# A change to a kernel

A Trainium2 kernel in raw Bass. Each change is traced through the code before it is run; then its result is given, and at the end why.

## The inputs

From the reference program:

~~~python
D_MODEL = 2048
BATCH = 1
SEQ = 256
DEPTH = 1
CHUNK = 64
Q_BLOCK = 128
FOX_HEADS = 8
FOX_HEAD_DIM = 128
FOX_WIDTH = FOX_HEADS * FOX_HEAD_DIM
HG_HEADS = 8
HG_KEY_DIM = 128
HG_VAL_DIM = 128
HG_KW = HG_HEADS * HG_KEY_DIM
HG_VW = HG_HEADS * HG_VAL_DIM
PEER_HEADS = 8
PEER_NKEYS = 128
PEER_EXPERTS = PEER_NKEYS * PEER_NKEYS
PEER_DKEY = 256
PEER_HALF = PEER_DKEY // 2
PEER_TOPK = 16
PEER_TOK_BLOCK = 128
EPS = 1e-6
SPLIT_SIZES = (FOX_WIDTH, FOX_WIDTH, FOX_WIDTH, FOX_HEADS,
               HG_KW, HG_KW, HG_VW, HG_VW,
               D_MODEL, D_MODEL)
N_IN = sum(SPLIT_SIZES)
kernel_name = "fox_hgrn2_peer_gated_hybrid"
_drawn_inputs = setup_inputs
def setup_inputs(seed: int = 0) -> dict:
    key = jax.random.key(seed)
    ks = jax.random.split(key, 16)
    f32 = jnp.float32
    nrm = lambda k, shape, s: (jax.random.normal(k, shape, f32) * s)
    return {
        "x": nrm(ks[0], (BATCH, SEQ, D_MODEL), 1.0),
        "norm1_g": 1.0 + nrm(ks[1], (DEPTH, D_MODEL), 0.02),
        "w_in": nrm(ks[2], (DEPTH, D_MODEL, N_IN), D_MODEL ** -0.5),
        "fox_f_bias": 2.0 + nrm(ks[3], (DEPTH, FOX_HEADS), 0.1),
        "hg_lb_logits": nrm(ks[4], (DEPTH + 1, HG_KW), 0.1),
        "hg_norm_g": 1.0 + nrm(ks[5], (DEPTH, HG_VW), 0.02),
        "w_a_up": nrm(ks[6], (DEPTH, FOX_WIDTH, D_MODEL), FOX_WIDTH ** -0.5),
        "w_b_up": nrm(ks[7], (DEPTH, HG_VW, D_MODEL), HG_VW ** -0.5),
        "w_o": nrm(ks[8], (DEPTH, D_MODEL, D_MODEL), D_MODEL ** -0.5),
        "norm2_g": 1.0 + nrm(ks[9], (DEPTH, D_MODEL), 0.02),
        "peer_wq": nrm(ks[10], (DEPTH, D_MODEL, PEER_HEADS * PEER_DKEY), D_MODEL ** -0.5),
        "peer_keys": nrm(ks[11], (DEPTH, PEER_HEADS, 2, PEER_NKEYS, PEER_HALF), PEER_HALF ** -0.5),
        "peer_u": nrm(ks[12], (DEPTH, PEER_EXPERTS, D_MODEL), D_MODEL ** -0.5),
        "peer_v": nrm(ks[13], (DEPTH, PEER_EXPERTS, D_MODEL), (PEER_HEADS * PEER_TOPK) ** -0.5),
        "norm_f_g": 1.0 + nrm(ks[14], (D_MODEL,), 0.02),
    }
def setup_inputs(seed=0):
    import zlib
    import numpy as np
    out = dict(_drawn_inputs(seed))
    spreads = {}
    factors = {'norm1_g': 4.518,
     'fox_f_bias': 3.882,
     'hg_lb_logits': 8.0,
     'hg_norm_g': 21.357,
     'norm2_g': 64.0,
     'norm_f_g': 7.763}
    for name, (base, spread) in spreads.items():
        noise = np.random.default_rng([zlib.crc32(name.encode()), seed]).standard_normal(out[name].shape)
        drawn = base * np.exp(spread * noise) if base else spread * noise
        out[name] = __import__('jax').numpy.asarray(drawn.astype(out[name].dtype))
    for name, factor in factors.items():
        out[name] = (out[name] * factor).astype(out[name].dtype)
    return out
~~~

## The kernel

This version passes the check below. Parts that the changes do not touch are left out, as marked.

~~~python
import numpy as np
import concourse.bass as bass
from concourse import mybir
from contextlib import ExitStack
P = 128
S = 256
NT = S // P
D = 2048
KD = D // P
H = 8
HW = H * P
GW = 512
# ... lines 13 to 15 left out
TOPK = 16
NSEL = H * TOPK
# ... lines 18 to 22 left out
COL_GB = COL_GA + D
G_HQF, G_HIG, G_FQK, G_FV, G_GA, G_AUP, G_GB, G_WO, G_WQ, G_END = 0, 4, 8, 12, 14, 18, 22, 30, 34, 38
UK = 4
def units_of(g):
    narrow = G_AUP <= g < G_GB or (G_GB <= g < G_WO and (g - G_GB) % 2)
    return (HW if narrow else D) // P // UK
UNIT0 = [sum(units_of(i) for i in range(g)) for g in range(G_END + 1)]
LEVELS = 8
MASKED = LEVELS - 1
SLOTS = 8
# ... lines 33 to 38 stand in the diff
VHALF = (slice(0, 768), slice(768, DW))
VPIECES = (((0, 512), (512, 768)), ((768, 1024), (1024, DW)))
BLOCKS = P
BATCHES = P // SC
CRING = 5
RAWS = 3
PIECES = 4
SPREAD_FROM, SPREAD_TWICE = 35, 57
IJ_GROUP = 45
# ... lines 48 to 62 left out
    uses += [(f"score{n}", n % 2) for n in range(4)]
    return uses
USES = scratch_uses()
def half_of(name):
    return dict(USES)[name]
def use_number(name):
    half, count = half_of(name), 0
    for other, h in USES:
        count += h == half
# ... lines 72 to 78 stand in the diff
    return range(min(BATCHES, first), min(BATCHES, first + (g >= SPREAD_FROM) + (g >= SPREAD_TWICE)))
def parts(g):
    first = 3 + g + (g + 3) // 4
    return range(min(56, first), min(56, first + 1 + (g % 4 == 0)))
def maker(n):
    return "dve" if n % PLACES == 7 else "act" if n % PLACES == 3 else "pool"
def halves(a, size):
    blocks = a.rearrange("p (n u h) -> p n u h", u=2, h=size // 2)
    return blocks[:, :, 0, :], blocks[:, :, 1, :]
class Chain:
    def __init__(self, engine, sem):
        self.engine, self.sem, self.n, self.turn = engine, sem, 0, 0
    def link(self, instruction):
        self.n += 1
        instruction.then_inc(self.sem, 1)
        self.engine.wait_ge(self.sem, self.n + self.turn)
# ... lines 95 to 99 left out
def build(nc, x, norm1_g, w_in, fox_f_bias, hg_lb_logits, hg_norm_g, w_a_up, w_b_up, w_o, norm2_g,
# ... lines 101 to 112 left out
    u_rows = peer_u.rearrange("l e d -> (l e) d")
    ctx = ExitStack()
    with ctx:
        def sb(name, shape, dt=fp32):
            return ctx.enter_context(nc.sbuf_tensor(name, shape, dt))
        def sem(name):
            return ctx.enter_context(nc.semaphore(name))
        ident = sb("ident", [P, P])
        fox_mask = sb("fox_mask", [P, S])
# ... lines 122 to 131 left out
        gsum = sb("gsum", [P, 2, H])
        KB = 256
        arena_at = (nc.sbuf_base + 31) // 32 * 32
        sb("arena", [P, 202 * KB])
        def at(name, kib, shape, dt=fp32):
            return nc.alloc_sbuf_tensor_at(name, [P, *shape], dt, offset=arena_at + int(kib * 1024))
        X = at("X", 0, [NT, D])
        hT_hi = at("hT_hi", 16, [KD, S], f32r)
        hT_lo = at("hT_lo", 32, [KD, S], f32r)
# ... lines 141 to 147 stand in the diff
        N1 = at("N1", 112, [NT, D])
        ob_hi = at("ob_hi", 112, [H, S], f32r)
        ob_lo = at("ob_lo", 120, [H, S], f32r)
        Z2 = at("Z2", 128, [16 * S])
        h2T_lo = at("h2T_lo", 128, [KD, S], f32r)
        ya_hi = at("ya_hi", 128, [H, S], f32r)
        ya_lo = at("ya_lo", 136, [H, S], f32r)
        V1 = at("V1", 144, [NT * HW])
        T1 = at("T1", 152, [16 * S])
        T2 = at("T2", 168, [16 * S])
        A2 = at("A2", 184, [3 * HW])
        masks = at("masks", 196, [LEVELS, P])
        weight_of1 = at("weight_of1", 32, [P, P])
        weight_of = [[at(f"weight_of0_{q}", kib, [P // PIECES, P]) for q, kib in enumerate((16, 128, 144, 168))],
                     [weight_of1[:, q * P // PIECES:(q + 1) * P // PIECES, :] for q in range(PIECES)]]
        v_raw = [at(f"v_raw{n}", kib, [DW]) for n, kib in enumerate((112, 117.5, 105))]
        v_hi, v_lo = at("v_hi", 184, [2, DW], f32r), at("v_lo", 160, [DW], f32r)
        e_hi, e_lo = at("e_hi", 97, [2, NT, 2 * P], f32r), at("e_lo", 101, [2, NT, 2 * P], f32r)
        gain_f = at("gain_f", 16, [D])
        starts = [at(f"starts{n}", kib, [CW]) for n, kib in enumerate((123, 125.5, 195, 197.5, 165.5))]
        ff_room = at("ff_room", 200, [2 * KB])
        room = [0]
        def carve(name, *shape, dt=fp32):
# ... lines 171 to 177 stand in the diff
        spot = [0]
        def spare(name, *shape, dt=fp32):
            lo, spot[0] = spot[0], spot[0] + int(np.prod(shape)) * 4
            assert spot[0] <= 12 * 1024
            return nc.alloc_sbuf_tensor_at(name, [P, *shape], dt, offset=arena_at + 184 * 1024 + lo)
        topv, topf, topi = spare("topv", 16, TOPK), spare("topf", 16, TOPK), spare("topi", 16, TOPK, dt=u32)
        best = spare("best", NT, NSEL)
        expert = at("expert", 200, [NT, NSEL], u32)
        bpos, bposf, rest = spare("bpos", 3, NSEL, dt=u32), spare("bposf", 3, NSEL), spare("rest", 2 * P)
        ij = spare("ij", NT, 2, NSEL)
        q_hg, k_hg = Z1[:, 0:8 * S], Z1[:, 8 * S:16 * S]
        o_hg = Z1[:, 0:8 * S].rearrange("p (t f) -> p t f", t=NT)
        hg_v, hg_gate = N1[:, :, 0:HW], N1[:, :, HW:D]
        fqT = Z2[:, 0:8 * S].rearrange("p (h s) -> p h s", h=H)
        fkT = Z2[:, 8 * S:16 * S].rearrange("p (h s) -> p h s", h=H)
        pqT = T2[:, D:2 * D].rearrange("p (a u s) -> p a u s", a=2, s=S)
# ... lines 194 to 197 left out
        gain1 = T1[:, 0:D]
# ... lines 199 to 203 left out
        gain2 = T1[:, 0:D]
        cand, hot = at("cand", 196, [2 * S]), at("hot", 198, [2 * S])
# ... lines 206 to 212 left out
        acc = ctx.enter_context(nc.psum_tensor("acc", [P, 2, 2 * GW], fp32))
# ... lines 214 to 217 left out
        unit_done, group_done = sem("unit_done"), sem("group_done")
# ... lines 219 to 223 left out
        r_ready, h2_ready = sem("r_ready"), sem("h2_ready")
# ... lines 225 to 232 left out
        ff_in, ff_abs, ff_exp = sem("ff_in"), sem("ff_abs"), sem("ff_exp")
        ff_log, c_ready, attn_ready, q_scaled = sem("ff_log"), sem("c_ready"), sem("attn_ready"), sem("q_scaled")
        fv_ready, gain_free, hg_gain_in = sem("fv_ready"), sem("gain_free"), sem("hg_gain_in")
        o_ready, ob_ready, ob_hi_ready, ob_split = sem("o_ready"), sem("ob_ready"), sem("ob_hi_ready"), sem("ob_split")
        logit_ready, exp_ready, p_ready = sem("logit_ready"), sem("exp_ready"), sem("p_ready")
        pT_ready, ya_in, ya_hi_ready, ya_split = sem("pT_ready"), sem("ya_in"), sem("ya_hi_ready"), sem("ya_split")
        ga_ready, gb_ready, gb_used = sem("ga_ready"), sem("gb_ready"), sem("gb_used")
        merged_hi, merged_split = sem("merged_hi"), sem("merged_split")
        keys_in, gain2_in, gain_f_in, keys_copied, q_copied = sem("keys_in"), sem("gain2_in"), sem("gain_f_in"), sem("keys_copied"), sem("q_copied")
# ... lines 242 to 249 stand in the diff
        a_dist, a_ready, b_hot_ready, hot_used, scattered = (
            sem("a_dist"), [sem("a_ready0"), sem("a_ready1_pool"), sem("a_ready1_dve"), sem("a_ready1_act")], sem("b_hot_ready"), sem("hot_used"), sem("scattered"))
        start_landed = [sem(f"start_landed{j}") for j in range(CRING)]
        x_added = sem("x_added")
        v_landed = [sem(f"v_landed{j}") for j in range(RAWS)]
        e_hi_ready, e_ready, v_hi_ready, v_ready, v_used = (
            sem("e_hi_ready"), sem("e_ready"), sem("v_hi_ready"), sem("v_ready"), sem("v_used"))
        y_summed, y_ready, out_done = sem("y_summed"), sem("y_ready"), sem("out_done")
        block = ctx.enter_context(nc.Block())
        @block.sync
        def _(sp):
# ... lines 261 to 290 left out
            load_loop(G_WQ, 4, wq_d, 0)
# ... lines 292 to 303 left out
            for n in range(2 * NT):
                t, cols = n // 2, slice(n % 2 * D // 2, (n % 2 + 1) * D // 2)
# ... lines 306 to 309 left out
        def _(pool):
# ... lines 311 to 314 left out
            steps.link(g.memset(fox_mask[:, :], 0.0))
            g.affine_select(out=ident[:, :], in_=ident[:, :], compare_op=ALU.not_equal, fill=1.0, base=0,
                            pattern=[[-1, P]], channel_multiplier=1).then_inc(consts_ready, 1)
            steps.link(g.affine_select(out=fox_mask[:, P:S], in_=fox_mask[:, P:S], compare_op=ALU.is_ge,
# ... lines 319 to 350 left out
                else:
                    last = g.tensor_copy(e_up, b_up)
                last.then_inc(diff_ready, 1)
            pool.wait_ge(gain_free, 1)
            pool.dma_start(hg_gain, hg_norm_g.partition_broadcast(P).rearrange("q l f -> q (l f)")
                           ).then_inc(hg_gain_in, 16)
            pool.wait_ge(ya_split, 2)
            pool.dma_start(keys_sb, keys_d).then_inc(keys_in, 16)
# ... lines 359 to 384 stand in the diff
                if maker(n) == "pool":
                    pool.wait_ge(hot_used, 2 + BATCHES + n - PLACES + 1)
                    pool.sem_inc(granted, 1)
                    for c in range(SC):
                        last = g.tensor_scalar(hot_a1[n % PLACES][:, c, :], iota_p, ijT[:, 1, 0, n * SC + c:n * SC + c + 1],
                                               None, ALU.is_equal)
                    last.then_inc(a_ready[1], 1)
            pool.wait_ge(h_used, 2)
            for s in range(NT * NSEL):
                if s == NSEL:
# ... lines 395 to 402 left out
                pool.indirect_dma_start(starts[s % CRING][:, :], None, v_gather[:, :],
                                        bass.IndirectOffsetOnAxis(ap=expert[:, s // NSEL, s % NSEL:s % NSEL + 1], axis=0)
                                        ).then_inc(start_landed[s % CRING], 16)
        @block.scalar
        def _(act):
            a = nc.scalar
            def hi(g, m, i=0, per=0):
# ... lines 410 to 413 left out
                a.activation(w_hi[:, m % 2, :, :], raw[:, m % 2, :, :], ACT.Copy).then_inc(hi_ready, 1)
# ... lines 415 to 418 left out
            a.activation(N1[:, 1, :], X[:, 1, :], ACT.Square, accum_out=stat[:, 0, 1:2]).then_inc(squared, 1)
# ... lines 420 to 422 left out
            def split_hi(name, to, ready):
                half = half_of(name)
                act.wait_ge(scr_ready[half], use_number(name))
                a.activation(to, scr[:, half, :].rearrange("p (k s) -> p k s", k=to.shape[1]),
                             ACT.Copy).then_inc(ready, 1)
# ... lines 428 to 434 left out
            a.activation(wff_hi[:, :, :], wff[:, :, :], ACT.Copy).then_inc(wff_hi_ready, 1)
# ... lines 436 to 481 left out
            def exps(pair):
                for n in range(4 * pair, 4 * pair + 4):
# ... lines 484 to 487 left out
                    a.activation(p, p, ACT.Exp, bias=fstat[:, 0, n:n + 1],
                                 accum_out=fstat[:, 1, n:n + 1]).then_inc(exp_ready, 1)
            def gate_a(n):
                act.wait_ge(group_done, G_GA + n + 1)
                a.activation(T1[:, n * 2 * GW:(n + 1) * 2 * GW], acc[:, n % 2, :], ACT.Sigmoid).then_inc(ga_ready, 1)
# ... lines 493 to 502 left out
            def hi_ya(n):
                act.wait_ge(ya_in, n + 1)
                a.activation(ya_hi[:, 4 * n:4 * n + 4, :], yaT[:, 4 * n:4 * n + 4, :], ACT.Copy).then_inc(ya_hi_ready, 1)
# ... lines 506 to 518 left out
            for n, t in enumerate((1, 0)):
                split_hi(f"ob{t}", ob_hi[:, :, t * P:(t + 1) * P], ob_hi_ready)
            hi(G_GB, 3)
            for n in range(4):
# ... lines 523 to 525 left out
                act.wait_ge(group_done, G_GB + 2 * n + 1)
                act.wait_ge(gb_used, 1 + n)
                a.activation(T2[:, 0:2 * GW], acc[:, 0, :], ACT.Sigmoid).then_inc(gb_ready, 1)
                act.wait_ge(gb_ready, n + 1)
                act.sem_inc(acc_free[0], 1)
            def hi_merged(n):
                act.wait_ge(gb_used, 2 + n)
                a.activation(hT_hi[:, 4 * n:4 * n + 4, :], merged[:, 4 * n:4 * n + 4, :], ACT.Copy
# ... lines 534 to 542 left out
            def square_x(n):
                act.wait_ge(normed, 4 + n + 1)
                for t in range(NT):
                    done = 1 + NT * n + t
                    act.wait_ge(squared, done)
                    a.activation(squares[:, done % 4, :], X[:, t, n * GW:(n + 1) * GW], ACT.Square,
                                 accum_out=stat[:, 5, 4 * t + n:4 * t + n + 1]).then_inc(squared, 1)
# ... lines 550 to 558 left out
            hi(G_WQ, 3)
            act.wait_ge(mean_ready, 3)
            a.activation(stat[:, 2, 0:NT], stat[:, 1, 0:NT], ACT.Sqrt).then_inc(root_ready, 1)
            hi(G_WQ + 1, 0)
            hi(G_WQ + 1, 1)
            act.wait_ge(r_ready, 1)
            for t in range(NT):
                a.activation(N1[:, t, :], N1[:, t, :], ACT.Copy, scale=stat[:, 3, t:t + 1]).then_inc(h2_ready, 1)
            hi(G_WQ + 1, 2)
            hi(G_WQ + 1, 3)
            with act.Fori(0, 2) as i:
                for m in range(4):
                    hi(G_WQ + 2, m, i, 4)
            def rows_to_psum(t):
                act.wait_ge(h2_ready, NT)
# ... lines 574 to 595 stand in the diff
                tokens = slice(n * SC, (n + 1) * SC)
                if t:
                    a.activation(weight_of1[:, :, tokens].rearrange("p a s -> p s a"), src, ACT.Copy
                                 ).then_inc(scattered, 1)
                    return
                for q in range(PIECES):
                    w = P // PIECES
                    to = weight_of[t][q][:, :, tokens].rearrange("p a s -> p s a")
                    last = a.activation(to, src[:, :, q * w:(q + 1) * w], ACT.Copy)
# ... lines 605 to 611 left out
                for c in range(SC):
                    last = a.activation(to[:, c, :], iota_p, ACT.Abs, scale=-1.0,
                                        bias=ijT[:, t, 0, n * SC + c:n * SC + c + 1])
                last.then_inc(a_dist, 1)
                made[0] += 1
                act.wait_ge(a_dist, made[0])
                a.activation(to, to, ACT.Relu, scale=-1.0, bias=1.0).then_inc(a_ready[3 if t else 0], 1)
            made = [0]
            rows_to_psum(0)
# ... lines 621 to 627 stand in the diff
                    act.wait_ge(ij_ready, 1)
                    hot_first(0, 0)
                for n in spread(i):
                    if n + 1 < BATCHES:
                        hot_first(0, n + 1)
                    scatter_out(0, n)
                if i == AHEAD_FROM:
                    act.wait_ge(ij_ready, 2)
                if AHEAD_FROM <= i < AHEAD_FROM + PLACES:
# ... lines 637 to 643 left out
            def high_e(pair):
# ... lines 645 to 647 left out
                for t in range(NT):
                    last = a.activation(e_hi[:, pair % 2, t, :],
                                        weight_of[t][q][:, at0:at0 + 2, :].rearrange("p a s -> p (a s)"), ACT.Copy)
                last.then_inc(e_hi_ready, 1)
            high_e(0)
            for n in range(BLOCKS):
# ... lines 654 to 656 left out
                a.activation(v_hi[:, n % 2, :], v_raw[n % RAWS][:, :], ACT.Copy).then_inc(v_hi_ready, 1)
                if n % 2 and n + 1 < BLOCKS:
                    high_e((n + 1) // 2)
            junk = weight_of[1][0][:, :, :].rearrange("p a s -> p (a s)")[:, 0:D]
            for n in range(NT):
                act.wait_ge(y_summed, n + 1)
                a.activation(junk, X[:, n, :], ACT.Square, accum_out=stat[:, 0, n:n + 1]).then_inc(squared, 1)
# ... lines 664 to 667 left out
        def _(dve):
# ... lines 669 to 675 left out
            def lo(g, m):
                dve.wait_ge(hi_ready, UNIT0[g] + m + 1)
                v.tensor_tensor(w_lo[:, m % 2, :, :], raw[:, m % 2, :, :], w_hi[:, m % 2, :, :].bitcast(fp32),
                                ALU.subtract).then_inc(lo_ready, 1)
# ... lines 680 to 682 left out
            def inverse_root(n, width, count):
                m, root, r, s = (stat[:, k, 0:n] for k in (1, 2, 3, 4))
                v.tensor_scalar(m, stat[:, 0, 0:n], 1.0 / width, EPS, ALU.mult, ALU.add).then_inc(mean_ready, 1)
                dve.wait_ge(root_ready, count)
                link(v.reciprocal(r, root))
                link(v.tensor_tensor(s, r, r, ALU.mult))
                link(v.tensor_tensor(s, s, m, ALU.mult))
                link(v.tensor_scalar(s, s, -0.5, 1.5, ALU.mult, ALU.add))
                link(v.tensor_tensor(r, r, s, ALU.mult))
# ... lines 692 to 704 left out
            link(v.scalar_tensor_tensor(out=N1[:, 0, :], in0=X[:, 0, :], scalar=1.0, in1=X[:, 0, :],
                                        op0=ALU.mult, op1=ALU.mult, accum_out=stat[:, 0, 0:1]))
            dve.wait_ge(squared, 1)
            inverse_root(NT, D, 1)
            dve.wait_ge(x_in[1], 16)
            dve.wait_ge(gain1_in, 16)
            for part in range(2):
                cols = slice(part * D // 2, (part + 1) * D // 2)
                for t in range(NT):
                    v.scalar_tensor_tensor(out=N1[:, t, cols], in0=X[:, t, cols], scalar=stat[:, 3, t:t + 1],
                                           in1=gain1[:, cols], op0=ALU.mult, op1=ALU.mult).then_inc(normed, 1)
# ... lines 716 to 725 left out
            link(v.tensor_tensor(lb[:, 2, :], lb[:, 0, :], lb[:, 1, :], ALU.add))
            link(v.reciprocal(lb[:, 2, :], lb[:, 2, :]))
            link(v.tensor_tensor(lb[:, 0, :], lb[:, 0, :], lb[:, 2, :], ALU.mult))
            link(v.tensor_scalar(lb[:, 1, :], lb[:, 0, :], -1.0, 1.0, ALU.mult, ALU.add))
            def copy_group(g, to):
                dve.wait_ge(group_done, g + 1)
                src = acc[:, g % 2, :]
# ... lines 733 to 740 left out
            def hig(n):
                copy_group(G_HIG + n, N1[:, :, n * GW:(n + 1) * GW])
# ... lines 743 to 767 left out
            for h in range(H):
                last = v.tensor_scalar(f[:, h * S:(h + 1) * S], k_hg[:, h * S:(h + 1) * S], lb[:, 1, h:h + 1],
                                       lb[:, 0, h:h + 1], ALU.mult, ALU.add)
# ... lines 771 to 775 left out
            v.tensor_scalar(k_hg, f, -1.0, 1.0, ALU.mult, ALU.add).then_inc(k_ready, 1)
# ... lines 777 to 779 left out
            link(v.tensor_tensor_scan(b_chunk, reset, b_tile, 0.0, ALU.mult, ALU.add))
# ... lines 781 to 784 left out
            v.tensor_tensor(bt[:, :, 1, :], bc[:, :, 1, :], bc[:, :, 0, CH - 1:CH].to_broadcast([P, 2 * H, CH]),
                            ALU.add).then_inc(b_ready, 1)
# ... lines 787 to 794 left out
            def times(lv):
# ... lines 796 to 798 left out
                v.tensor_tensor(e_lo, e_lo, k_lo, ALU.mult)
                v.tensor_tensor(e_up, e_up, q_up, ALU.mult).then_inc(level_ready, 1)
# ... lines 801 to 843 left out
            v.tensor_scalar(Z2[:, 0:8 * S], Z2[:, 0:8 * S], SCALE, None, ALU.mult).then_inc(q_scaled, 1)
            half = scratch("forget")
            v.tensor_scalar(ff[:, 0, :], scr[0:H, half, 0:S], ff_bias[:, 0:1], None, ALU.add).then_inc(ff_in, 1)
# ... lines 847 to 854 left out
            link(v.tensor_tensor_scan(ff[:, 1, :], ff[:, 0, :], ff[:, 2, :], 0.0, ALU.mult, ALU.add))
            v.tensor_scalar(neg_c, ff[:, 1, :], -1.0, None, ALU.mult).then_inc(c_ready, 1)
# ... lines 857 to 876 left out
            def shift(pair):
# ... lines 878 to 880 left out
                for b in range(2):
                    h = 2 * pair + b
                    src = scr[:, half, b * GW:b * GW + 384]
                    for t in range(NT):
                        n, at0, width = 2 * h + t, (0, P)[t], (t + 1) * P
                        link(v.scalar_tensor_tensor(out=prob[:, b, at0:at0 + width], in0=src[:, at0:at0 + width],
                                                    scalar=c_tok[:, t, h:h + 1], in1=fox_mask[:, S - width:S],
                                                    op0=ALU.add, op1=ALU.add))
# ... lines 889 to 891 left out
            def normalize(pair):
                for b in range(2):
# ... lines 894 to 896 left out
                    for t in range(NT):
                        n, at0, width = 2 * h + t, (0, P)[t], (t + 1) * P
                        last = v.tensor_scalar(prob[:, b, at0:at0 + width], prob[:, b, at0:at0 + width],
                                               fstat[:, 2, n:n + 1], None, ALU.mult)
# ... lines 901 to 946 left out
            def times_ya(n):
                dve.wait_ge(group_done, G_AUP + n + 1)
                dve.wait_ge(ga_ready, n + 1)
                part = T1[:, n * 2 * GW:(n + 1) * 2 * GW]
                v.tensor_tensor(part, part, acc[:, n % 2, :], ALU.mult).then_inc(acc_free[n % 2], 1)
# ... lines 952 to 954 left out
            link(v.tensor_tensor(sq, o_flat, o_flat, ALU.mult))
            lo(G_AUP + 1, 1)
            times_ya(0)
            link(v.tensor_reduce(stat[:, 0, :], sq.rearrange("p (u n) -> p u n", n=P), AX.X, ALU.add))
# ... lines 959 to 962 left out
            link(v.tensor_tensor(o_heads, o_heads, stat[:, 3, :].unsqueeze(2).to_broadcast([P, 16, P]), ALU.mult))
            lo(G_AUP + 3, 0)
            dve.wait_ge(hg_gain_in, 16)
            link(v.tensor_tensor(o_hg, o_hg, hg_gain.unsqueeze(1).to_broadcast([P, NT, HW]), ALU.mult))
# ... lines 967 to 969 left out
            v.tensor_tensor(o_hg, o_hg, hg_gate, ALU.mult).then_inc(ob_ready, 1)
# ... lines 971 to 974 left out
            for n, t in enumerate((1, 0)):
# ... lines 976 to 984 left out
            def add_yb(n):
                dve.wait_ge(group_done, G_GB + 2 * n + 2)
# ... lines 987 to 989 left out
                part = T1[:, n * 2 * GW:(n + 1) * 2 * GW]
                link(v.tensor_tensor(gated, T2[:, 0:2 * GW], acc[:, 1, :], ALU.mult))
                dve.sem_inc(acc_free[1], 1)
                v.tensor_tensor(part, part, gated, ALU.add).then_inc(gb_used, 1)
# ... lines 994 to 1019 left out
            def add_residual(n):
                dve.wait_ge(group_done, G_WO + n + 1)
                cols = slice(n * GW, (n + 1) * GW)
                part = X[:, :, cols]
                link(v.tensor_tensor(part, part, acc[:, n % 2, :].rearrange("p (t n) -> p t n", t=NT), ALU.add))
                dve.sem_inc(acc_free[n % 2], 1)
                dve.wait_ge(gain2_in, 16)
                v.tensor_tensor(N1[:, :, cols], part, gain2[:, cols].unsqueeze(1).to_broadcast([P, NT, GW]),
                                ALU.mult).then_inc(normed, 1)
# ... lines 1029 to 1036 left out
            lo(G_WQ, 0)
            lo(G_WQ, 1)
            add_residual(3)
            lo(G_WQ, 2)
            lo_h(3, True)
            lo(G_WQ, 3)
            dve.wait_ge(squared, 1 + 4 * NT)
            link(v.tensor_reduce(stat[:, 0, 0:NT], stat[:, 5, 0:4 * NT].rearrange("p (t n) -> p t n", t=NT),
                                 AX.X, ALU.add))
            inverse_root(NT, D, 3)
# ... lines 1047 to 1054 left out
            def top_keys(t, u):
                top16(topv[:, u, :], scores[t][:, u, :], topi[:, u, :])
            def select_part(t, pair, part):
                us, hs = slice(4 * pair, 4 * pair + 4), slice(2 * pair, 2 * pair + 2)
                ks = slice(2 * pair * TOPK, 2 * (pair + 1) * TOPK)
                tv = topv[:, us, :].rearrange("p (h c) k -> p h c k", c=2)
                tf = topf[:, us, :].rearrange("p (h c) k -> p h c k", c=2)
                if part < 4:
                    top_keys(t, 4 * pair + part)
                if part == 4:
                    link(v.tensor_copy(topf[:, us, :], topi[:, us, :]))
                    cands = cand.rearrange("p (h i j) -> p h i j", i=TOPK, j=TOPK)
                    link(v.tensor_tensor(cands, tv[:, :, 0, :].unsqueeze(3).to_broadcast([P, 2, TOPK, TOPK]),
                                         tv[:, :, 1, :].unsqueeze(2).to_broadcast([P, 2, TOPK, TOPK]), ALU.add))
                if part in (4, 5):
                    h = part - 4
                    kh = slice((2 * pair + h) * TOPK, (2 * pair + h + 1) * TOPK)
                    top16(best[:, t, kh], cand[:, h * S:(h + 1) * S], bpos[:, 0, kh])
                if part == 6:
                    v.tensor_scalar(bpos[:, 1, ks], bpos[:, 0, ks], 4, None, ALU.logical_shift_right)
                    link(v.tensor_scalar(bpos[:, 2, ks], bpos[:, 0, ks], TOPK - 1, None, ALU.bitwise_and))
                    link(v.tensor_copy(bposf[:, 0:2, ks], bpos[:, 1:3, ks]))
                if part in (6, 7):
                    c = part - 6
                    hots = hot.rearrange("p (m i) -> p m i", i=TOPK)
                    hot4 = hot.rearrange("p (h m i) -> p h m i", m=TOPK, i=TOPK)
                    link(v.tensor_tensor(hots, bposf[:, c, ks].unsqueeze(2).to_broadcast([P, 2 * TOPK, TOPK]),
                                         iota16[:, :].unsqueeze(1).to_broadcast([P, 2 * TOPK, TOPK]), ALU.is_equal))
                    link(v.tensor_tensor(hot4, hot4, tf[:, :, c, :].unsqueeze(2).to_broadcast([P, 2, TOPK, TOPK]),
                                         ALU.mult))
                    link(v.tensor_reduce(ij[:, t, c, ks], hots, AX.X, ALU.add))
                if part == 7:
                    link(v.scalar_tensor_tensor(out=bposf[:, 2, ks], in0=ij[:, t, 0, ks], scalar=float(P),
                                                in1=ij[:, t, 1, ks], op0=ALU.mult, op1=ALU.add))
                    v.tensor_copy(expert[:, t, ks], bposf[:, 2, ks]).then_inc(expert_ready, 1)
            def later_part(n):
                pairs = n // 8 + 1
                select_part(pairs // 4, pairs % 4, n % 8)
            def copy_q(n):
                copy_group(G_WQ + n, T2[:, D + n % 2 * 2 * GW:D + (n % 2 + 1) * 2 * GW])
                copied(G_WQ + n)
                dve.sem_inc(q_copied, 1)
            def copy_scores(n):
                half = scratch(f"score{n}")
                for t in range(NT):
                    link(v.tensor_scalar(scores[t][:, 4 * n:4 * n + 4, :],
# ... lines 1101 to 1120 stand in the diff
            copy_scores(3)
            later_part(2)
            def hot_second(t, n):
                dve.wait_ge(hot_used, t * BATCHES + 1 + n)
                for c in range(SC):
                    token = slice(n * SC + c, n * SC + c + 1)
                    last = v.tensor_scalar(hot_b[:, n % 2, c, :], iota_p, ijT[:, t, 1, token], gateT[:, t, token],
                                           ALU.is_equal, ALU.mult)
                last.then_inc(b_hot_ready, 1)
            def hot_first(n):
                dve.wait_ge(hot_used, 2 + BATCHES + n - PLACES + 1)
# ... lines 1132 to 1150 stand in the diff
                dve.wait_ge(gate_exp, t + 1)
# ... lines 1152 to 1164 stand in the diff
                dve.wait_ge(ij_landed, t + 1)
                v.tensor_copy(ijT[:, t, :, :], scr[:, 0, 0:2 * P].rearrange("p (c s) -> p c s", c=2)
                              ).then_inc(ij_ready, 1)
                dve.wait_ge(ij_ready, t + 1)
            def copy_gate(t):
# ... lines 1170 to 1179 stand in the diff
                            later_part(n)
                if i == GROUPS // 2 - 1:
                    copy_ij(0)
                if i == GROUPS // 2 + 1:
                    weights(0)
                    dve.sem_inc(h_used, 1)
                if i == GROUPS // 2 + 2:
                    copy_gate(0)
                if i == IJ_GROUP:
# ... lines 1189 to 1206 left out
            def add_start(s):
                t, k = s // NSEL, s % NSEL
# ... lines 1209 to 1211 left out
                v.scalar_tensor_tensor(out=X[:, t, 0:CW], in0=starts[s % CRING][:, :], scalar=weight[:, t, k:k + 1],
                                       in1=X[:, t, 0:CW], op0=ALU.mult, op1=ALU.add).then_inc(x_added, 1)
            low_e(0)
            for n in range(BLOCKS):
                dve.wait_ge(v_hi_ready, n + 1)
                for c, cols in enumerate(VHALF):
# ... lines 1218 to 1224 left out
            dve.wait_ge(x_added, NT * NSEL)
            y = [acc[:, :, :].rearrange("p a n -> p (a n)"), scr[:, :, :].rearrange("p a n -> p (a n)")]
            dve.wait_ge(v_used, 2 * BLOCKS)
            for t in range(NT):
                v.tensor_tensor(X[:, t, CW:D], y[t][:, 0:DW], X[:, t, CW:D], ALU.add).then_inc(y_summed, 1)
            dve.wait_ge(squared, 1 + 4 * NT + NT)
            inverse_root(NT, D, 4)
            dve.wait_ge(gain_f_in, 16)
            for n in range(2 * NT):
                t, cols = n // 2, slice(n % 2 * D // 2, (n % 2 + 1) * D // 2)
                v.scalar_tensor_tensor(out=X[:, t, cols], in0=X[:, t, cols], scalar=stat[:, 3, t:t + 1],
                                       in1=gain_f[:, cols], op0=ALU.mult, op1=ALU.mult).then_inc(y_ready, 1)
        @block.tensor
        def _(pe):
# ... lines 1239 to 1245 left out
            def transposed_unit(g, m, src, i=0, per=0):
# ... lines 1247 to 1251 left out
                for k in range(UK):
                    kk = m * UK + k
                    for f in range(FB):
                        to, cols = acc[:, g % 2, f * S:(f + 1) * S], slice(f * P, (f + 1) * P)
# ... lines 1256 to 1262 left out
            def natural_unit(g, m, src, i=0, per=0):
# ... lines 1264 to 1268 left out
                for k in range(UK):
                    kk = m * UK + k
                    for t in range(NT):
                        to, cols = acc[:, g % 2, t * GW:(t + 1) * GW], slice(t * P, (t + 1) * P)
# ... lines 1273 to 1277 left out
            def finish(g, i=0, per=0):
                pe.wait_ge(unit_done, UNIT0[g + 1] + i * per)
                pe.sem_inc(group_done, 1)
# ... lines 1281 to 1289 left out
            def transpose_norm(name, n):
                half = enter(name)
                for k in range(4):
                    for t in range(NT):
                        at0 = k * S + t * P
                        last = t_.transpose(scr[:, half, at0:at0 + P],
                                            N1[:, t, (4 * n + k) * P:(4 * n + k + 1) * P], ident[:, :])
# ... lines 1297 to 1445 left out
            for g in range(G_WO + 1, G_WQ):
# ... lines 1447 to 1460 left out
                                         start=True, stop=True)
                done(f"score{n}", last)
            for n in range(4):
                g = G_WQ + n
                for m in range(4):
                    if n == 0:
                        pe.wait_ge(h_ready, 4 + m + 1)
                    transposed_unit(g, m, (h2T_hi, h2T_lo))
# ... lines 1469 to 1475 stand in the diff
            def turn_ij(t):
                if t:
                    pe.wait_ge(ij_ready, t)
                pe.wait_ge(expert_ready, 4 * t + 4)
                for c in range(2):
                    last = t_.transpose(scr[:, 0, c * P:(c + 1) * P], ij[:, t, c, :], ident[:, :])
                last.then_inc(ij_landed, 1)
            def turn_gate(t):
                pe.wait_ge(weight_ready, t + 1)
                t_.transpose(scr[:, 1, 0:P], weight[:, t, :], ident[:, :]).then_inc(gate_landed, 1)
            def scatter(t, n):
# ... lines 1487 to 1491 left out
                else:
                    by = maker(n)
                    earlier = sum(maker(m) == by for m in range(PLACES, n + 1))
# ... lines 1495 to 1513 left out
            for n in range(BLOCKS):
                pe.wait_ge(e_ready, n // 2 + 1)
                e_cols = slice(n % 2 * P, (n % 2 + 1) * P)
                for c in range(2):
                    pe.wait_ge(v_ready, 2 * n + c + 1)
                    for t in range(NT):
                        flat = (acc, scr)[t][:, :, :].rearrange("p a n -> p (a n)")
# ... lines 1521 to 1531 left out
def kernel(**inputs):
# ... lines 1533 to 1539 left out
    laid["v_dense"] = peer_v[:, CW:D].reshape(P, P, DW).transpose(1, 0, 2)
# ... lines 1541 to 1545 left out
    args.append(nc.dram_tensor("out_0", (1, S, D), mybir.dt.float32, kind="ExternalOutput").ap())
    build(nc, *args)
    return run(nc, [arrays], core_ids=[0]).results[0]["out_0"]
~~~

## The check

Each version is built for the chip and then run in the instruction-level simulator with its race detector on. The run must end, and the outputs must be finite and agree with the reference within bounds. A version can fail by a data race, a semaphore race, a deadlock, NaN or inf, wrong values, a read of memory that it has not written, or a refusal by the build. The simulator fills memory that was never written with NaN and refuses most reads of bytes that still belong to an earlier tile.

## Change 1, to the kernel above

~~~diff
--- before.py
+++ after.py
@@ -33,6 +33,8 @@
 GATHERS = NT * NSEL
 FOUR = 4
 GROUPS = GATHERS // FOUR
+ROW_AT = (24, 152, 32, 40, 48, 56, 64, 72, 80, 88)
+LAST_TEN = 124
 SC = 4
 CW = 640
 DW = D - CW
@@ -72,7 +74,15 @@
         if other == name:
             return count
 def on_pool(q):
-    return q % FOUR == FOUR - 1 and q != GATHERS - 1
+    return q % FOUR == FOUR - 1 and FOUR <= q < GATHERS - 1
+def buffer_of(q):
+    if q < FOUR:
+        return q
+    if q < LAST_TEN:
+        return (q - FOUR) % len(ROW_AT)
+    return 2 + (q - LAST_TEN) % SLOTS
+def uses_before(q, j):
+    return sum(buffer_of(p) == j for p in range(q))
 def spread(g):
     twice = 2 * max(0, g - SPREAD_TWICE)
     first = max(0, min(g, SPREAD_TWICE) - SPREAD_FROM) + twice
@@ -141,7 +151,7 @@
         raw = at("raw", 48, [2, UK, GW])
         w_hi = at("w_hi", 64, [2, UK, GW], f32r)
         w_lo = at("w_lo", 80, [2, UK, GW], f32r)
-        slots = at("slots", 32, [SLOTS, D])
+        slots = [at(f"slots{j}", kib, [D]) for j, kib in enumerate(ROW_AT)]
         scores = [at("scores0", 16, [16, P]), at("scores1", 160, [16, P])]
         Z1 = at("Z1", 96, [16 * S])
         h2T_hi = at("h2T_hi", 96, [KD, S], f32r)
@@ -171,7 +181,8 @@
             lo, room[0] = room[0], room[0] + int(np.prod(shape)) * 4
             assert room[0] <= 16 * 1024
             return nc.alloc_sbuf_tensor_at(name, [P, *shape], dt, offset=arena_at + 96 * 1024 + lo)
-        weight, gate, hid = carve("weight", NT, NSEL), carve("gate", NSEL), carve("hid", 4, NSEL)
+        hid_sum = fox_mask[:, :].rearrange("p (t k) -> p t k", t=NT)
+        weight, gate, hid = carve("weight", NT, NSEL), carve("gate", NSEL), carve("hid", 2, NSEL)
         ijT, gateT = carve("ijT", NT, 2, P), carve("gateT", NT, P)
         hot_a, hot_b = carve("hot_a", 2, SC, P), carve("hot_b", 2, SC, P)
         hot_a1 = [at(f"hot_a1_{n}", kib, [SC, P]) for n, kib in enumerate((160, 162, 164, 166, 184, 188, 190, 192))]
@@ -242,8 +253,8 @@
         h_used = sem("h_used")
         shifted, gate_exp, expert_ready = sem("shifted"), sem("gate_exp"), sem("expert_ready")
         granted, granted_w = sem("granted"), sem("granted_w")
-        row_landed = [sem(f"row_landed{j}") for j in range(SLOTS)]
-        row_used = [sem(f"row_used{j}") for j in range(SLOTS)]
+        row_landed = [sem(f"row_landed{j}") for j in range(len(ROW_AT))]
+        row_used = [sem(f"row_used{j}") for j in range(len(ROW_AT))]
         h2_rows, product_ready = sem("h2_rows"), sem("product_ready")
         tanh_in, tanh_ready, weight_ready = sem("tanh_in"), sem("tanh_ready"), sem("weight_ready")
         ij_landed, ij_ready, gate_landed, gateT_ready = sem("ij_landed"), sem("ij_ready"), sem("gate_landed"), sem("gateT_ready")
@@ -359,26 +370,28 @@
             pool.wait_ge(merged_split, 4)
             pool.dma_start(gain2, norm2_g.partition_broadcast(P).rearrange("q l f -> q (l f)")).then_inc(gain2_in, 16)
             def gather(q):
-                t, k, j = q // NSEL, q % NSEL, q % SLOTS
+                t, k, j = q // NSEL, q % NSEL, buffer_of(q)
                 if k % (2 * TOPK) == 0:
                     pool.wait_ge(expert_ready, q // (2 * TOPK) + 1)
-                if q == 2:
+                if q == 0:
+                    pool.wait_ge(group_done, G_WQ)
+                if q == 2 * FOUR:
                     pool.wait_ge(group_done, G_END)
-                if q >= SLOTS:
-                    pool.wait_ge(row_used[j], q // SLOTS)
+                if uses_before(q, j):
+                    pool.wait_ge(row_used[j], uses_before(q, j))
                 pool.sem_inc(granted, 1)
-                pool.indirect_dma_start(slots[:, j, :], None, u_rows,
+                pool.indirect_dma_start(slots[j][:, :], None, u_rows,
                                         bass.IndirectOffsetOnAxis(ap=expert[:, t, k:k + 1], axis=0)
                                         ).then_inc(row_landed[j], 16)
             def product(q):
-                j = q % SLOTS
-                pool.wait_ge(row_landed[j], 16 * (q // SLOTS + 1))
-                g.tensor_tensor(slots[:, j, :], slots[:, j, :], N1[:, q // NSEL, :], ALU.mult).then_inc(product_ready, 1)
+                j = buffer_of(q)
+                pool.wait_ge(row_landed[j], 16 * (uses_before(q, j) + 1))
+                g.tensor_tensor(slots[j][:, :], slots[j][:, :], N1[:, q // NSEL, :], ALU.mult).then_inc(product_ready, 1)
             pool.wait_ge(h2_ready, NT)
             for n in range(GROUPS):
                 for q in range(FOUR * n, FOUR * n + FOUR):
                     gather(q)
-                if n:
+                if on_pool(FOUR * n - 1):
                     product(FOUR * n - 1)
             pool.wait_ge(ij_ready, 2)
             for n in range(PLACES, BATCHES):
@@ -574,22 +587,22 @@
                 if t:
                     for q in range(NSEL - SLOTS, NSEL):
                         if not on_pool(q):
-                            act.wait_ge(row_used[q % SLOTS], q // SLOTS + 1)
+                            act.wait_ge(row_used[buffer_of(q)], uses_before(q + 1, buffer_of(q)))
                 for half in range(2):
                     if t == 0:
                         act.wait_ge(acc_free[half], 1 + G_END // 2)
                     a.activation(acc[:, half, :], N1[:, t, half * 2 * GW:(half + 1) * 2 * GW], ACT.Copy
                                  ).then_inc(h2_rows, 1)
             def sum_product(q):
-                act.wait_ge(product_ready, q // FOUR + 1)
-                row = slots[:, q % SLOTS, :]
-                a.activation(row, row, ACT.Copy, accum_out=hid[:, q // NSEL, q % NSEL:q % NSEL + 1]
-                             ).then_inc(row_used[q % SLOTS], 1)
+                act.wait_ge(product_ready, sum(map(on_pool, range(q + 1))))
+                row = slots[buffer_of(q)][:, :]
+                a.activation(row, row, ACT.Copy, accum_out=hid_sum[:, q // NSEL, q % NSEL:q % NSEL + 1]
+                             ).then_inc(row_used[buffer_of(q)], 1)
             def weight_curves(t):
                 act.wait_ge(shifted, t + 1)
                 a.activation(gate[:, :], gate[:, :], ACT.Exp).then_inc(gate_exp, 1)
                 act.wait_ge(tanh_in, t + 1)
-                a.activation(hid[:, 2, :], hid[:, 2, :], ACT.Tanh).then_inc(tanh_ready, 1)
+                a.activation(hid[:, 0, :], hid[:, 0, :], ACT.Tanh).then_inc(tanh_ready, 1)
             def scatter_out(t, n):
                 act.wait_ge(hot_used, 2 + t * BATCHES + n + 1)
                 src = scr[:, n % 2, SC * P:2 * SC * P].rearrange("p (s a) -> p s a", a=P)
@@ -621,7 +634,7 @@
             for i in range(GROUPS):
                 if i == GROUPS // 2 - 1:
                     rows_to_psum(1)
-                if i < GROUPS - 1:
+                if on_pool(FOUR * i + FOUR - 1):
                     sum_product(FOUR * i + FOUR - 1)
                 if i == GROUPS // 2 + 1:
                     weight_curves(0)
@@ -1101,20 +1114,47 @@
                                          scr[:, half, t * GW:(t + 1) * GW].rearrange("p (u n) -> p u n", n=P),
                                          stat[:, 3, t:t + 1], None, ALU.mult))
                 dve.sem_inc(scr_free[half], 1)
-            for n in range(1, 4):
-                lo(G_WQ + n, 0)
-                lo(G_WQ + n, 1)
-                copy_q(n - 1)
-                lo(G_WQ + n, 2)
-                copy_scores(n - 1)
-                if n < 3:
-                    top_keys(0, 2 * n - 2)
-                lo(G_WQ + n, 3)
-                if n < 3:
-                    top_keys(0, 2 * n - 1)
-                else:
-                    for part in range(4, 8):
-                        select_part(0, 0, part)
+            def dot(q):
+                t, k, j = q // NSEL, q % NSEL, buffer_of(q)
+                row = N1[:, t, :]
+                if q >= FOUR and k >= 2:
+                    dve.wait_ge(h2_rows, 2 * t + 2)
+                    row = acc[:, :, :].rearrange("p a n -> p (a n)")
+                dve.wait_ge(row_landed[j], 16 * (uses_before(q, j) + 1))
+                v.scalar_tensor_tensor(out=slots[j][:, :], in0=slots[j][:, :], scalar=1.0, in1=row,
+                                       op0=ALU.mult, op1=ALU.mult, accum_out=hid_sum[:, t, k:k + 1]
+                                       ).then_inc(row_used[j], 1)
+            lo(G_WQ + 1, 0)
+            copy_q(0)
+            lo(G_WQ + 1, 1)
+            copy_scores(0)
+            select_part(0, 0, 0)
+            lo(G_WQ + 1, 2)
+            select_part(0, 0, 1)
+            select_part(0, 0, 2)
+            lo(G_WQ + 1, 3)
+            select_part(0, 0, 3)
+            select_part(0, 0, 4)
+            lo(G_WQ + 2, 0)
+            select_part(0, 0, 5)
+            lo(G_WQ + 2, 1)
+            copy_q(1)
+            select_part(0, 0, 6)
+            lo(G_WQ + 2, 2)
+            select_part(0, 0, 7)
+            copy_scores(1)
+            lo(G_WQ + 2, 3)
+            dve.wait_ge(h2_ready, NT)
+            lo(G_WQ + 3, 0)
+            dot(0)
+            lo(G_WQ + 3, 1)
+            copy_q(2)
+            dot(1)
+            lo(G_WQ + 3, 2)
+            copy_scores(2)
+            dot(2)
+            lo(G_WQ + 3, 3)
+            dot(3)
             copy_q(3)
             later_part(0)
             later_part(1)
@@ -1132,19 +1172,9 @@
                 v.tensor_tensor(hot_a1[n % PLACES][:, :, :], iota_p.unsqueeze(1).to_broadcast([P, SC, P]),
                                 ijT[:, 1, 0, n * SC:(n + 1) * SC].unsqueeze(2).to_broadcast([P, SC, P]),
                                 ALU.is_equal).then_inc(a_ready[2], 1)
-            def dot(q):
-                t, k, j = q // NSEL, q % NSEL, q % SLOTS
-                row = N1[:, t, :]
-                if k >= 2:
-                    dve.wait_ge(h2_rows, 2 * t + 2)
-                    row = acc[:, :, :].rearrange("p a n -> p (a n)")
-                dve.wait_ge(row_landed[j], 16 * (q // SLOTS + 1))
-                v.scalar_tensor_tensor(out=slots[:, j, :], in0=slots[:, j, :], scalar=1.0, in1=row,
-                                       op0=ALU.mult, op1=ALU.mult, accum_out=hid[:, t, k:k + 1]
-                                       ).then_inc(row_used[j], 1)
             def weights(t):
-                for j in range(SLOTS):
-                    dve.wait_ge(row_used[j], (t + 1) * NSEL // SLOTS)
+                for j in range(len(ROW_AT)):
+                    dve.wait_ge(row_used[j], uses_before((t + 1) * NSEL, j))
                 g3 = gate[:, :].rearrange("p (h k) -> p h k", h=H)
                 b3 = best[:, t, :].rearrange("p (h k) -> p h k", h=H)
                 v.tensor_tensor(g3, b3, b3[:, :, 0:1].to_broadcast([P, H, TOPK]), ALU.subtract).then_inc(shifted, 1)
@@ -1152,13 +1182,13 @@
                 link(v.tensor_reduce(gsum[:, 0, :], g3, AX.X, ALU.add))
                 link(v.reciprocal(gsum[:, 1, :], gsum[:, 0, :]))
                 link(v.tensor_tensor(g3, g3, gsum[:, 1, :].unsqueeze(2).to_broadcast([P, H, TOPK]), ALU.mult))
-                z, w = hid[:, t, :], hid[:, 2, :]
+                z, w = hid_sum[:, t, :], hid[:, 0, :]
                 link(v.tensor_tensor(w, z, z, ALU.mult))
                 link(v.tensor_scalar(w, w, TANH_A * TANH_B, TANH_A, ALU.mult, ALU.add))
                 v.tensor_tensor(w, w, z, ALU.mult).then_inc(tanh_in, 1)
                 dve.wait_ge(tanh_ready, t + 1)
-                link(v.scalar_tensor_tensor(out=hid[:, 3, :], in0=w, scalar=1.0, in1=z, op0=ALU.add, op1=ALU.mult))
-                v.scalar_tensor_tensor(out=weight[:, t, :], in0=hid[:, 3, :], scalar=0.5, in1=gate[:, :],
+                link(v.scalar_tensor_tensor(out=hid[:, 1, :], in0=w, scalar=1.0, in1=z, op0=ALU.add, op1=ALU.mult))
+                v.scalar_tensor_tensor(out=weight[:, t, :], in0=hid[:, 1, :], scalar=0.5, in1=gate[:, :],
                                        op0=ALU.mult, op1=ALU.mult).then_inc(weight_ready, 1)
                 dve.wait_ge(weight_ready, t + 1)
             def copy_ij(t):
@@ -1170,10 +1200,9 @@
                 dve.wait_ge(gate_landed, t + 1)
                 v.tensor_copy(gateT[:, t, :], scr[:, 1, 0:P]).then_inc(gateT_ready, 1)
                 dve.wait_ge(gateT_ready, t + 1)
-            dve.wait_ge(h2_ready, NT)
             for i in range(GROUPS):
                 for q in range(FOUR * i, FOUR * i + FOUR):
-                    if not on_pool(q):
+                    if q >= FOUR and not on_pool(q):
                         dot(q)
                     if q % FOUR == 1:
                         for n in parts(i):
@@ -1469,7 +1498,7 @@
                     if n == 0 and m == 1:
                         pe.wait_ge(normed, 8)
                         transpose_norm("h23", 3)
-                    if n and m == 1:
+                    if n and m == (n > 1):
                         score(n - 1)
                 finish(g)
             score(3)
~~~

### Trace

1. The diff, hunk by hunk.
- Constants: `ROW_AT` (ten KiB offsets) and `LAST_TEN = 124`.
- `on_pool` now excludes q < 4; `buffer_of` and `uses_before` are new.
- `slots` becomes ten separate 8 KiB tensors at `ROW_AT`.
- `hid_sum` views `fox_mask`; `hid` shrinks from 4 to 2 rows, so later `carve` names move down 1 KiB.
- `row_landed` and `row_used` grow from 8 to 10 each.
- Pool: `gather` and `product` get new indices, a `group_done >= G_WQ` wait at q = 0, and the `G_END` wait at q = 8.
- ACT: `rows_to_psum`, `sum_product` and the Tanh row are re-indexed.
- DVE: the G_WQ sequence is unrolled with early selection and dots 0..3; `weights` is re-indexed; the `h2_ready` wait moves up.
- PE: `score(0)` follows unit m = 0 instead of m = 1.

2. Buffer sequence. q 0..3 take buffers 0..3. q 4..123 take (q-4)%10, which is 120 uses, 12 each. q 124..255 take 2..9, eight per round. q=4 has `uses_before(4,0)` = 1, so it waits `row_used[0] >= 1`, and `dot(4)` waits `row_landed[0] >= 32`. q=14 takes buffer 0 with two earlier uses. q=124 takes buffer 2 after 1+12 = 13 uses, the latest being q=116. Can a wait be met by a wrong increment? Each new gather waits for all earlier uses of its buffer, and each use waits for its landing, so both counters climb strictly one use at a time.

3. Pool's own cycle. Pool issues gathers of group n, then `product(4n-1)`. A gather in group n must not need a product above 4n-5. With the distance of 8 (q >= 124), q=4n+3 needs exactly 4n-5, issued in the preceding trip. The joint at 124..131 also goes back 8 (116..123). With distance 10, q=17 in group 4 needs product 7, issued at n=2. q 4..7 need only `dot(0..3)`, and `on_pool(3)` is false. At n=0, `on_pool(-1)` fails `FOUR <= q`. No cycle is left here.

4. Product counting. Pool makes 7, 11, ..., 251, which is 62 products. `sum_product(7)` waits for 1, and 251 for 62. ACT at i=63 tests `on_pool(255)`, false; DVE does 255. Every column of `hid_sum` is written: 0..3 by early dots, the rest by DVE or ACT.

5. Early gathers' bytes. Buffers 0, 2 and 3 cover 24-48 KiB, in `hT_hi` and `hT_lo`; `scores0` ends at 24. PE's last use of those in G_WO is closed by `pool.wait_ge(group_done, G_WQ)`. Buffer 1 is 152-160, the `gain2` half of T1. Its last printed reader is `add_residual(3)` on DVE, which precedes `select_part(0, 0, 7)`, whose `expert_ready` increment gather 0 awaits. `scores1` begins at 160. The aliases `squares` and the key tensors are left out, so their bytes cannot be checked; ACT's squares are at least ordered, because DVE waits `squared` before selecting.

6. Later gathers' bytes. Do q 4..7 hit live weights? They reuse buffers 0..3 only. q=8 is the first at buffer 4 (48 KiB, `raw`), and exactly there stands `pool.wait_ge(group_done, G_END)`, after the matmuls that consume the last weight splits.

7. Buffers 0 and 1 against `weight_of0_0` (16-32) and `weight_of0_2` (144-160). Buffer 0's last row is q=114, buffer 1's 115. ACT writes these pieces in `scatter_out(0, n)` after `hot_used`. The DVE's `hot_second` follows `weights(0)`, which waits `row_used[j]` for all ten buffers over q < 128. That covers 114 and the ACT sum of 115. The later `weight_of1` at 32-96 has the same guard with t=1.

8. `hid_sum` on `fox_mask`. Its printed readers after Pool's setup are those in `shift`, linked on DVE, long before the dots. The old `hid` sat in 97.5-99.5, inside `h2T_hi` (96-112), which PE still reads when `dot(0)` runs; the new place avoids that. The remaining `hid` rows are touched first in `weights(0)`, after G_END. The reads of `z` wait for every buffer's full count.

9. Shifted carve. Sizes in KiB are 1, 0.5, 1, 2, 1, 4, 4, total 13.5 of 16. `ijT` is now 98.5-100.5, so `e_hi` slot 0 (97-99) overlaps it. Could `high_e(0)` overwrite a live index? It reads all tokens of `weight_of1`, hence follows ACT's scatters, each waiting `hot_used`; PE's last scatter comes after the hot matrices made from `ijT`. `weight` stays at 96-97, clear of `e_hi`. `v_raw2` at 105 still overlaps only `hot_a` and `hot_b`; its load wait is left out.

10. The DVE and PE interleave.
- DVE runs lo(WQ+1,0), `copy_q(0)`, lo(WQ+1,1), `copy_scores(0)`. PE runs unit(WQ+1,0), `score(0)`, unit 1. `copy_q(0)` needs only group WQ, finished by PE first; `score(0)` needs that copy.
- For n=2, PE does units 0 and 1, then `score(1)`; DVE has lo 0, lo 1, `copy_q(1)`, lo 2, parts, `copy_scores(1)`. lo(WQ+2,3) needs slot 1 from unit 1, already ahead of the score.
- For n=3, `copy_q(2)` follows lo 1 and `copy_scores(2)` follows lo 2, matching `score(2)` after m=1.
- `pqT` slot 0 is rewritten by `copy_q(2)` after `copy_scores(0)` saw `score(0)` end, and slot 1 by `copy_q(3)` after `copy_scores(1)`. Both reuses are covered.

11. `select_part(0, 0, 0..7)` reads scores units 0..3, written by `copy_scores(0)`, before it. Pair 1 comes in `later_part`, after `copy_scores(1)`. `expert` columns 0..31 are complete at the first increment, and the gather waits again at k = 32.

12. Early dots. `dve.wait_ge(h2_ready, NT)` precedes lo(WQ+3,0) and the dots. ACT makes it before hi(WQ+1,2), already consumed by then, so it cannot block. Dots 0..3 read N1, since `q >= FOUR` fails; acc still holds matmuls. Gather 0 needs `expert_ready` 1, `h2_ready` and `group_done` 34, all earlier, so `dot(0)` ends.

13. `rows_to_psum(1)` awaits 120, 121, 122, 124, 125 and 126 at their true counts, e.g. `row_used[2] >= 14` for 124. DVE reads of acc for t=0 are then finished; 128 and 129 use N1. Gather 131 needs `sum_product(123)`, one ACT trip earlier, so no hang.

14. Legality. The dots keep both inputs at partition 0, and Pool's product stays SBUF-only, as the Trainium skill's PSUM page requires of GpSimd. Four semaphores are added; the total is not fully printed.

15. Weighing. No printed line gives a fault. The riskiest new access is the early gather into 24-48 and 152-160 during G_WQ, closed by the `group_done` G_WQ wait and the `expert_ready` wait; the residual risk is an omitted alias in 152-160 or another use of `fox_mask`. The forecast is a pass.

Verdict before the run: it passes the check (chance of passing: 82 in 100).

### Result

The version passed the check. It also gave the right result on a Trainium2 chip.

## Why change 1 passed

A near version read memory that it had not written, or went out of bounds:

~~~text
RuntimeError: Attempt to read data for sbuf tensor h2T_hi_68 (id: 40) accessed memory that's potentially conflicting with
  - hid_102 (line 183, 
~~~

From that version to this one (the hunks that bear on the fault; 3 others are left out):

~~~diff
--- before.py
+++ after.py
@@ -182,5 +182,6 @@
             assert room[0] <= 16 * 1024
             return nc.alloc_sbuf_tensor_at(name, [P, *shape], dt, offset=arena_at + 96 * 1024 + lo)
-        weight, gate, hid = carve("weight", NT, NSEL), carve("gate", NSEL), carve("hid", 4, NSEL)
+        hid_sum = fox_mask[:, :].rearrange("p (t k) -> p t k", t=NT)
+        weight, gate, hid = carve("weight", NT, NSEL), carve("gate", NSEL), carve("hid", 2, NSEL)
         ijT, gateT = carve("ijT", NT, 2, P), carve("gateT", NT, P)
         hot_a, hot_b = carve("hot_a", 2, SC, P), carve("hot_b", 2, SC, P)
@@ -1122,5 +1123,5 @@
                 dve.wait_ge(row_landed[j], 16 * (uses_before(q, j) + 1))
                 v.scalar_tensor_tensor(out=slots[j][:, :], in0=slots[j][:, :], scalar=1.0, in1=row,
-                                       op0=ALU.mult, op1=ALU.mult, accum_out=hid[:, t, k:k + 1]
+                                       op0=ALU.mult, op1=ALU.mult, accum_out=hid_sum[:, t, k:k + 1]
                                        ).then_inc(row_used[j], 1)
             lo(G_WQ + 1, 0)
~~~

The easiest place to break was where the early dots put their sums. `dot(0)` to `dot(3)` now run on DVE between and right after the `lo(G_WQ + 3, ...)` calls, while PE still reads `h2T_hi` (96 to 112 KiB) for the last query group.

In the near version `accum_out=hid[:, t, k:k + 1]` wrote the old four-row `hid`. `weight` takes 1 KiB and `gate` 0.5 KiB, so it lay at 97.5 to 99.5 KiB. Columns 0 to 3 of its first row fall in block kk = 1 of `h2T_hi` (97 to 98), which unit m = 0 reads. The message names exactly `h2T_hi` as the tensor read and `hid` as the conflict. The reading unit is likely m = 0 of group `G_WQ + 3`, since `dot(0)` follows `lo(G_WQ + 3, 0)`.

`hid_sum = fox_mask[:, :].rearrange(...)` moves the sums outside the arena. The printed use of `fox_mask` in `shift` is long past on the same engine. The two remaining `hid` rows are first written in `weights(0)`, after `copy_q(3)` has waited for the last group.

The deciding rule comes from the message: most reads of a tensor are refused after an overlapping one has taken the bytes read, unless the tensor has written them again.

The trace in hindsight. The forecast was right. Step 8 decided it: the old `hid` at 97.5 to 99.5 KiB lies inside `h2T_hi`, "which PE still reads when `dot(0)` runs". The near run confirms that. Step 15 ranks the early gathers as the riskiest access instead, though their waits also hold. Recounted and right: 13 uses of buffer 2 before q = 124, 62 products, 13.5 KiB carved, `row_used[2] >= 14`. Steps 5, 9 and 14 rested partly on left-out lines: aliases in 152 to 160 KiB, the load wait of `v_raw2`, and the semaphore total. The pass settles these doubts for the simulator, and the correct chip run agrees.

To carry over. When work is moved earlier across a phase boundary, check the bytes of its small outputs, such as an `accum_out` column, as well as its large buffers, against tensors that the earlier phase still reads.
